# A change to a kernel

A Trainium2 kernel in Tile for eight cores. Each change is traced through the code before it is run; then its result is given, and at the end why.

## The inputs

From the reference program:

~~~python
D_MODEL = 1024
BATCH = 1
SEQ = 1024
DEPTH = 1
HEAD_DIM = 64
MIX_WIDTH = D_MODEL
A_WIDTH = MIX_WIDTH // 2
B_WIDTH = MIX_WIDTH - A_WIDTH
A_HEADS = A_WIDTH // HEAD_DIM
B_HEADS = B_WIDTH // (2 * HEAD_DIM)
DIL_PATTERNS = ((128, 1), (512, 4), (2048, 16))
BAND_BLOCK = 128
Q_BLOCK = 128
N_EXPERTS = 32
TOP_K = 4
D_FF = D_MODEL
SWIGLU_LIMIT = 7.0
SWIGLU_ALPHA = 1.702
MOE_BLOCK = 128
RMS_EPS = 1e-6
ATTN_SCALE = HEAD_DIM ** -0.5
IN_SIZES = (A_WIDTH, A_WIDTH, A_WIDTH, B_WIDTH, B_WIDTH, B_WIDTH)
IN_WIDTH = sum(IN_SIZES)
IN_SPLITS = tuple(int(v) for v in np.cumsum(IN_SIZES)[:-1])
kernel_name = 'hymba_style_dilated_diffattn_moe_block'
_drawn_inputs = setup_float32
def setup_float32(seed: int = 0) -> dict:
    key = jax.random.key(0)
    ks = jax.random.split(key, 24)
    def nrm(k, shape, scale):
        return jax.random.normal(k, shape, jnp.float32) * scale
    def gain(k, shape):
        return 1.0 + nrm(k, shape, 0.05)
    L = DEPTH
    return {
        'x': nrm(ks[0], (BATCH, SEQ, D_MODEL), 1.0),
        'c': nrm(ks[1], (BATCH, D_MODEL), 1.0),
        'w_ada': nrm(ks[2], (L, D_MODEL, 6 * D_MODEL), 0.5 * D_MODEL ** -0.5),
        'b_ada': nrm(ks[3], (L, 6 * D_MODEL), 0.02),
        'norm1_g': gain(ks[4], (L, D_MODEL)),
        'w_in': nrm(ks[5], (L, D_MODEL, IN_WIDTH), D_MODEL ** -0.5),
        'a_q_norm_g': gain(ks[6], (L, HEAD_DIM)),
        'a_k_norm_g': gain(ks[7], (L, HEAD_DIM)),
        'b_q_norm_g': gain(ks[8], (L, HEAD_DIM)),
        'b_k_norm_g': gain(ks[9], (L, HEAD_DIM)),
        'lambda_q1': nrm(ks[10], (L, HEAD_DIM), 0.1),
        'lambda_k1': nrm(ks[11], (L, HEAD_DIM), 0.1),
        'lambda_q2': nrm(ks[12], (L, HEAD_DIM), 0.1),
        'lambda_k2': nrm(ks[13], (L, HEAD_DIM), 0.1),
        'diff_norm_g': gain(ks[14], (L, 2 * HEAD_DIM)),
        'w_out': nrm(ks[15], (L, MIX_WIDTH, D_MODEL), MIX_WIDTH ** -0.5),
        'norm2_g': gain(ks[16], (L, D_MODEL)),
        'w_router': nrm(ks[17], (L, D_MODEL, N_EXPERTS), D_MODEL ** -0.5),
        'b_router': nrm(ks[18], (L, N_EXPERTS), 0.01),
        'w_gate_up': nrm(ks[19], (L, N_EXPERTS, D_MODEL, 2 * D_FF), D_MODEL ** -0.5),
        'b_gate_up': nrm(ks[20], (L, N_EXPERTS, 2 * D_FF), 0.01),
        'w_down': nrm(ks[21], (L, N_EXPERTS, D_FF, D_MODEL), D_FF ** -0.5),
        'b_down': nrm(ks[22], (L, N_EXPERTS, D_MODEL), 0.01),
    }
def setup_float32(seed=0):
    import zlib
    import numpy as np
    out = dict(_drawn_inputs(seed))
    spreads = {}
    factors = {'norm1_g': 3.248,
     'a_q_norm_g': 8.0,
     'a_k_norm_g': 8.0,
     'b_q_norm_g': 5.846,
     'b_k_norm_g': 5.38,
     'lambda_q1': 200.0,
     'lambda_q2': 72.592,
     'diff_norm_g': 4.256,
     'b_router': 15.411,
     'b_gate_up': 40.199,
     'b_down': 48.97,
     'norm2_g': 3.112,
     'lambda_k2': 8.0}
    for name, (base, spread) in spreads.items():
        noise = np.random.default_rng([zlib.crc32(name.encode()), seed]).standard_normal(out[name].shape)
        drawn = base * np.exp(spread * noise) if base else spread * noise
        out[name] = jnp.asarray(drawn.astype(out[name].dtype))
    for name, factor in factors.items():
        out[name] = (out[name] * factor).astype(out[name].dtype)
    return out
def setup_inputs():
    return {k: jnp.asarray(v).astype(jnp.bfloat16) for k, v in setup_float32(0).items()}
~~~

## The kernel

This version passes the check below.

~~~python
import numpy as np
from concourse import mybir
import concourse.bass as bass
from concourse.kernels.custom_comms import mesh
G8 = [list(range(8))]
BF = mybir.dt.bfloat16
F16 = mybir.dt.float16
F32 = mybir.dt.float32
I32 = mybir.dt.int32
AF = mybir.ActivationFunctionType
OP = mybir.AluOpType
AX = mybir.AxisListType
NEG = -60000.0
def input_shard_spec():
    ax = ("core_a", "core_b", "hbm")
    return {
        "w_ada": (None, None, ax),
        "b_ada": (None, ax),
        "w_gate_up": (None, ax, None, None),
        "b_gate_up": (None, ax, None),
        "w_down": (None, ax, None, None),
    }
def host_tables():
    i = np.arange(128)
    u = np.arange(1024)
    def lnc(d):
        c = (d >= 0) * ((d <= 128) * 1.0 + ((d % 4 == 0) & (d <= 512)) + (d % 16 == 0))
        return np.where(c > 0, np.log(np.maximum(c, 1)), NEG)
    def caus(d):
        return np.where(d >= 0, 0.0, NEG)
    t = {}
    t["tabA"] = lnc(i[:, None] - (u[None, :] - 896)).astype(np.float16)
    t["tab2A"] = np.stack([lnc(d * 128 + i[None, :] - i[:, None]) for d in range(8)], 1).reshape(128, 1024).astype(np.float16)
    tb, tb2 = [], []
    for par in range(2):
        tb.append(caus(par * 128 + i[:, None] - (u[None, :] - 768)))
        tb2.append(np.stack([caus((par - k) * 128 + i[None, :] - i[:, None]) for k in range(2)], 1).reshape(128, 256))
    t["tabB"] = np.stack(tb).astype(np.float16)
    t["tab2B"] = np.stack(tb2).astype(np.float16)
    sl = []
    for r in range(8):
        sa = 2.0 ** -(r + 1)
        sb = 2.0 ** -(2 * (r // 2 + 1))
        sl.append(np.stack([sa * u, sb * u, sb * u])[None])
    t["slrow"] = np.stack(sl).astype(np.float16)
    t["identh"] = np.eye(128).astype(np.float16)
    tri = (i[:, None] < i[None, :]).astype(np.float16)
    t["tri"] = tri
    return t
def kernel(tc, ins, outs):
    nc = tc.nc
    out = outs[0]
    pid = nc.partition_id()
    par = pid % 2
    T = {k: nc.inline_tensor(v, name="ct_" + k) for k, v in host_tables().items()}
    import contextlib
    es = contextlib.ExitStack()
    with es:
        dp = es.enter_context(tc.tile_pool(name="dram", bufs=1, space=bass.MemoryType.DRAM))
        cp = es.enter_context(tc.sbuf_pool(name="const", bufs=1))
        wp = es.enter_context(tc.sbuf_pool(name="wts", bufs=1))
        psA = es.enter_context(tc.tile_pool(name="psA", bufs=2, space=bass.MemoryType.PSUM))
        psB = es.enter_context(tc.tile_pool(name="psB", bufs=4, space=bass.MemoryType.PSUM))
        def pA(shape, dt=F32):
            return psA.tile(shape, dt, name="pa", tag="pa")
        def pB(shape, dt=F32):
            return psB.tile(shape, dt, name="pb", tag="pb")
        mm = nc.tensor.matmul
        V, S, GP = nc.vector, nc.scalar, nc.gpsimd
        hall = dp.tile([1024, 1024], F16, name="hall")
        part = dp.tile([1152, 1024], BF, name="part")
        gd = dp.tile([16, 128], F16, name="gd")
        identh = cp.tile([128, 128], F16, name="identh")
        identb = cp.tile([128, 128], BF, name="identb")
        tri = cp.tile([128, 128], F16, name="tri")
        eps = cp.tile([128, 1], F32, name="eps")
        ones16 = cp.tile([128, 128], F16, name="ones16")
        vrow = cp.tile([128, 128], BF, name="vrow")
        vcol = cp.tile([128, 128], F32, name="vcol")
        gateB = cp.tile([128, 2, 1024], F16, name="gateB")
        x2 = cp.tile([128, 1024], F32, name="x2")
        modc = cp.tile([128, 48], F32, name="modc")
        G2 = cp.tile([128, 8], F32, name="G2")
        bdn = cp.tile([32, 1024], BF, name="bdn")
        iotac = cp.tile([128, 128], F16, name="iotac")
        V.memset(eps[:], 1e-6)
        V.memset(ones16[:], 1.0)
        V.memset(vrow[:], 0.0)
        nc.sync.dma_start(out=vrow[0:8, :], in_=ins["c"][0].rearrange("(a b) -> a b", b=128))
        nc.sync.dma_start(out=identh[:], in_=T["identh"][:, :])
        ap_ = None
        loads = [("norm1_g", 8, 8), ("norm2_g", 16, 8), ("b_ada", 24, 6)]
        for nm, r0, n in loads:
            nc.sync.dma_start(out=vrow[r0:r0 + n, :], in_=ins[nm][0].rearrange("(a b) -> a b", b=128))
        nc.sync.dma_start(out=vrow[30:94, :], in_=ins["b_gate_up"][0].rearrange("e (a b) -> (e a) b", b=128))
        nc.sync.dma_start(out=vrow[94:95, :], in_=ins["diff_norm_g"][0:1, :])
        for k, nm in enumerate(["a_q_norm_g", "a_k_norm_g", "b_q_norm_g", "b_k_norm_g", "lambda_q1", "lambda_k1", "lambda_q2", "lambda_k2"]):
            nc.scalar.dma_start(out=vrow[95 + k:96 + k, 0:64], in_=ins[nm][0:1, :])
        ap = es.enter_context(contextlib.ExitStack())
        at = ap.enter_context(tc.sbuf_pool(name="att", bufs=1))
        at2 = ap.enter_context(tc.sbuf_pool(name="att2", bufs=2))
        e1s = ap.enter_context(contextlib.ExitStack())
        e1 = e1s.enter_context(tc.sbuf_pool(name="early", bufs=1))
        wada = e1.tile([128, 8, 768], BF, name="wada", tag="r2")
        wsrc = ins["w_ada"][0].rearrange("(k p) n -> p k n", p=128)
        for h in range(2):
            nc.sync.dma_start(out=wada[:, 4 * h:4 * h + 4, :], in_=wsrc[:, 4 * h:4 * h + 4, :])
        xsb = e1.tile([128, 8, 1024], BF, name="xsb")
        xsrc = ins["x"][0].rearrange("(t p) d -> p t d", p=128)
        for h in range(4):
            nc.sync.dma_start(out=xsb[:, 2 * h:2 * h + 2, :], in_=xsrc[:, 2 * h:2 * h + 2, :])
        wraw = e1.tile([128, 8, 576], BF, name="wraw")
        wi = ins["w_in"][0].rearrange("(k p) n -> p k n", p=128)
        hB = pid // 2
        nc.sync.dma_start(out=wraw[:, :, 0:64], in_=wi[:, :, bass.ds(pid * 64, 64)])
        nc.sync.dma_start(out=wraw[:, :, 64:128], in_=wi[:, :, bass.ds(pid * 64 + 512, 64)])
        nc.sync.dma_start(out=wraw[:, :, 256:320], in_=wi[:, :, bass.ds(pid * 64 + 1024, 64)])
        nc.sync.dma_start(out=wraw[:, :, 448:576], in_=wi[:, :, bass.ds(hB * 128 + 1536, 128)])
        nc.sync.dma_start(out=wraw[:, :, 128:256], in_=wi[:, :, bass.ds(hB * 128 + 2048, 128)])
        nc.sync.dma_start(out=wraw[:, :, 320:448], in_=wi[:, :, bass.ds(hB * 128 + 2560, 128)])
        kT = at.tile([65, 3, 1024], F16, name="kT")
        nc.sync.dma_start(out=kT[64:65, :, :], in_=T["slrow"][bass.ds(pid, 1), 0, :, :])
        tabA = at.tile([128, 1024], F16, name="tabA")
        tab2A = at.tile([128, 1024], F16, name="tab2A")
        tabB = e1.tile([128, 1024], F16, name="tabB")
        tab2B = at.tile([128, 256], F16, name="tab2B")
        nc.sync.dma_start(out=tabA[:], in_=T["tabA"][:, :])
        nc.sync.dma_start(out=tab2A[:], in_=T["tab2A"][:, :])
        nc.sync.dma_start(out=tabB[:], in_=T["tabB"][bass.ds(par, 1), :, :].rearrange("o p n -> p (o n)"))
        nc.sync.dma_start(out=tab2B[:], in_=T["tab2B"][bass.ds(par, 1), :, :].rearrange("o p n -> p (o n)"))
        nc.sync.dma_start(out=tri[:], in_=T["tri"][:, :])
        gu_t, dn_t = {}, {}
        def load_expert(e):
            gu = wp.tile([128, 8, 2048], BF, name="gu", tag="gu")
            dn = wp.tile([128, 8, 1024], BF, name="dn", tag="dn")
            gs = ins["w_gate_up"][0, e].rearrange("(k p) n -> p k n", p=128)
            ds_ = ins["w_down"][0, e].rearrange("(k p) n -> p k n", p=128)
            for h in range(2):
                nc.sync.dma_start(out=gu[:, 4 * h:4 * h + 4, :], in_=gs[:, 4 * h:4 * h + 4, :])
            nc.sync.dma_start(out=dn[:], in_=ds_)
            gu_t[e], dn_t[e] = gu, dn
        load_expert(0)
        wr = at.tile([128, 8, 32], BF, name="wr")
        nc.sync.dma_start(out=wr[:], in_=ins["w_router"][0].rearrange("(k p) n -> p k n", p=128))
        brr = at.tile([1, 32], BF, name="brr")
        nc.sync.dma_start(out=brr[:], in_=ins["b_router"][0:1, :])
        nc.sync.dma_start(out=bdn[:], in_=ins["b_down"][0])
        xmine = at.tile([128, 1024], BF, name="xmine")
        nc.sync.dma_start(out=xmine[:], in_=ins["x"][0, bass.ds(pid * 128, 128), :])
        pass
        V.tensor_copy(identb[:], identh[:])
        pv = pB([128, 128], BF)
        nc.tensor.transpose(pv[:], vrow[:], identb[:])
        V.tensor_copy(vcol[:], pv[:])
        sc = at.tile([128, 8], F32, name="sc")
        S.activation(sc[:], vcol[:, 0:8], AF.Exp, scale=-1.0)
        V.tensor_scalar_add(sc[:], sc[:], 1.0)
        V.reciprocal(sc[:], sc[:])
        V.tensor_tensor(out=sc[:], in0=sc[:], in1=vcol[:, 0:8], op=OP.mult)
        c2 = at.tile([128, 8, 2], F16, name="c2")
        V.tensor_copy(c2[:, :, 0], sc[:])
        V.tensor_tensor(out=c2[:, :, 1], in0=sc[:], in1=c2[:, :, 0], op=OP.subtract)
        pm = pB([128, 6, 2])
        for j in range(6):
            for k in range(8):
                mm(pm[:, j, :], lhsT=wada[:, k, j * 128:(j + 1) * 128], rhs=c2[:, k, :], start=(k == 0), stop=(k == 7))
        mloc = at.tile([128, 6], F32, name="mloc")
        V.tensor_reduce(out=mloc[:], in_=pm[:], axis=AX.X, op=OP.add)
        V.tensor_tensor(out=mloc[:], in0=mloc[:], in1=vcol[:, 24:30], op=OP.add)
        mesh.tile_mesh_allgather_device(tc, modc[:].rearrange("p (r f) -> p r f", r=8), mloc[:], "R p f -> S p R f", replica_groups=G8)
        G1 = at.tile([128, 8], F32, name="G1")
        V.scalar_tensor_tensor(out=G1[:], in0=modc[:, 8:16], scalar=1.0, in1=vcol[:, 8:16], op0=OP.add, op1=OP.mult)
        V.scalar_tensor_tensor(out=G2[:], in0=modc[:, 32:40], scalar=1.0, in1=vcol[:, 16:24], op0=OP.add, op1=OP.mult)
        sh16 = at.tile([128, 16], F16, name="sh16")
        V.tensor_copy(sh16[:, 0:8], modc[:, 0:8])
        V.tensor_copy(sh16[:, 8:16], modc[:, 24:32])
        ws = e1.tile([128, 8, 576], F16, name="ws", tag="r2")
        for k in range(8):
            V.tensor_scalar_mul(ws[:, k, :], wraw[:, k, :], G1[:, k:k + 1])
        ssx = at.tile([128, 8], F32, name="ssx")
        rstd = at.tile([128, 8], F32, name="rstd")
        xT = e1.tile([128, 8, 1024], BF, name="xT")
        for t in range(8):
            jk = at2.tile([128, 1024], BF, name="jk", tag="jk")
            S.activation(jk[:], xsb[:, t, :], AF.Square, accum_out=ssx[:, t:t + 1])
            pt = pB([128, 8, 128], BF)
            for k in range(8):
                nc.tensor.transpose(pt[:, k, :], xsb[:, t, k * 128:(k + 1) * 128], identb[:])
            V.tensor_copy(xT[:, :, t * 128:(t + 1) * 128], pt[:])
        S.activation(rstd[:], ssx[:], AF.Ln, bias=eps[:], scale=1.0 / 1024)
        S.activation(rstd[:], rstd[:], AF.Exp, scale=-0.5)
        rstdq = at.tile([128, 4], F32, name="rstdq")
        V.tensor_copy(rstdq[:].unsqueeze(2), rstd[:].rearrange("p (s two) -> p s two", two=2)[:, :, bass.ds(par, 1)])
        bB = e1.tile([128, 576], F32, name="bB")
        pb1 = pB([128, 448])
        for k in range(8):
            mm(pb1[:], lhsT=sh16[:, k:k + 1].to_broadcast([128, 128]), rhs=wraw[:, k, 0:448], start=(k == 0), stop=(k == 7))
        S.copy(bB[:, 0:448], pb1[:])
        pb2 = pB([128, 128])
        for k in range(8):
            mm(pb2[:], lhsT=sh16[:, k:k + 1].to_broadcast([128, 128]), rhs=wraw[:, k, 448:576], start=(k == 0), stop=(k == 7))
        S.copy(bB[:, 448:576], pb2[:])
        gq = at.tile([128, 2], F32, name="gq")
        V.scalar_tensor_tensor(out=gq[:, 0:1], in0=vcol[:, 95:96], scalar=0.125, in1=vcol[:, 96:97], op0=OP.mult, op1=OP.mult)
        V.scalar_tensor_tensor(out=gq[:, 1:2], in0=vcol[:, 97:98], scalar=0.125, in1=vcol[:, 98:99], op0=OP.mult, op1=OP.mult)
        ones32 = at.tile([128, 128], F32, name="ones32")
        V.memset(ones32[:], 1.0)
        lp = at.tile([128, 2], F32, name="lp")
        V.tensor_tensor(out=lp[:, 0:1], in0=vcol[:, 99:100], in1=vcol[:, 100:101], op=OP.mult)
        V.tensor_tensor(out=lp[:, 1:2], in0=vcol[:, 101:102], in1=vcol[:, 102:103], op=OP.mult)
        pl = pB([128, 2])
        mm(pl[:], lhsT=ones32[:], rhs=lp[:], start=True, stop=True)
        le = at.tile([128, 2], F32, name="le")
        S.activation(le[:], pl[:], AF.Exp)
        nlam = at.tile([128, 1], F32, name="nlam")
        V.scalar_tensor_tensor(out=nlam[:], in0=le[:, 1:2], scalar=-0.2, in1=le[:, 0:1], op0=OP.add, op1=OP.subtract)
        qTa = at.tile([65, 1024], F16, name="qTa")
        qTb = at.tile([65, 2, 512], F16, name="qTb")
        vA = at.tile([128, 8, 65], F16, name="vA")
        vB = at.tile([128, 8, 129], F16, name="vB")
        V.memset(qTa[64:65, :], 1.0)
        V.memset(qTb[64:65, :, :], 1.0)
        V.memset(vA[:, :, 64:65], 1.0)
        V.memset(vB[:, :, 128:129], 1.0)
        def headnorm(ps, rs, c0, n, qn):
            w = n * 64
            tq = at2.tile([128, 256], F32, name="tq", tag="tq")
            V.scalar_tensor_tensor(out=tq[:, :w], in0=ps, scalar=rs, in1=bB[:, c0:c0 + w], op0=OP.mult, op1=OP.add)
            sq = at2.tile([128, 256], F32, name="sq", tag="sq")
            S.activation(sq[:, :w], tq[:, :w], AF.Square)
            s4 = at2.tile([128, 4], F32, name="s4", tag="s4")
            V.tensor_reduce(out=s4[:, :n], in_=sq[:, :w].rearrange("p (a b) -> p a b", b=64), axis=AX.X, op=OP.add)
            S.activation(s4[:, :n], s4[:, :n], AF.Ln, bias=eps[:], scale=1.0 / 64)
            S.activation(s4[:, :n], s4[:, :n], AF.Exp, scale=-0.5)
            V.tensor_tensor(out=qn[:, :w].rearrange("p (a b) -> p a b", b=64), in0=tq[:, :w].rearrange("p (a b) -> p a b", b=64),
                            in1=s4[:, :n].unsqueeze(2).to_broadcast([128, n, 64]), op=OP.mult)
        for t in range(8):
            tk = slice(t * 128, (t + 1) * 128)
            pp = pB([128, 448])
            for k in range(8):
                mm(pp[:], lhsT=xT[:, k, tk], rhs=ws[:, k, 0:448], start=(k == 0), stop=(k == 7))
            V.scalar_tensor_tensor(out=vA[:, t, 0:64], in0=pp[:, 256:320], scalar=rstd[:, t:t + 1], in1=bB[:, 256:320], op0=OP.mult, op1=OP.add)
            V.scalar_tensor_tensor(out=vB[:, t, 0:128], in0=pp[:, 320:448], scalar=rstd[:, t:t + 1], in1=bB[:, 320:448], op0=OP.mult, op1=OP.add)
            qn = at2.tile([128, 256], F16, name="qn", tag="qn")
            headnorm(pp[:, 0:256], rstd[:, t:t + 1], 0, 4, qn)
            pt = pB([64, 4, 128], F16)
            for j in range(4):
                nc.tensor.transpose(pt[:, j, :], qn[:, j * 64:(j + 1) * 64], identh[:])
            V.tensor_scalar_mul(qTa[0:64, tk], pt[:, 0, :], gq[0:64, 0:1])
            S.copy(kT[0:64, :, tk], pt[:, 1:4, :])
        for s in range(4):
            pp = pB([128, 128])
            for k in range(8):
                mm(pp[:], lhsT=xT[:, k, bass.ds(par * 128 + s * 256, 128)], rhs=ws[:, k, 448:576], start=(k == 0), stop=(k == 7))
            qn = at2.tile([128, 256], F16, name="qn", tag="qn")
            headnorm(pp[:], rstdq[:, s:s + 1], 448, 2, qn)
            pt = pB([64, 2, 128], F16)
            for j in range(2):
                nc.tensor.transpose(pt[:, j, :], qn[:, j * 64:(j + 1) * 64], identh[:])
            V.tensor_scalar_mul(qTb[0:64, :, s * 128:(s + 1) * 128], pt[:], gq[0:64, 1:2])
        e2 = ap.enter_context(tc.sbuf_pool(name="late", bufs=1))
        wout = e2.tile([128, 8, 1024], BF, name="wout")
        nc.sync.dma_start(out=wout[:], in_=ins["w_out"][0].rearrange("(k p) n -> p k n", p=128))
        zt = e2.tile([128, 1024], BF, name="zt")
        GP.memset(zt[:], 0.0)
        nc.sync.dma_start(out=part[:].rearrange("(a p) n -> p a n", p=128), in_=zt[:].unsqueeze(1).to_broadcast([128, 9, 1024]))
        mx = at.tile([128, 16], F32, name="mx")
        r16 = at.tile([128, 16], F16, name="r16")
        def attend(q, ki, nb, tab, tab2, col, vt, vw):
            n = nb * 128
            p1 = pA([128, 1024])
            for c in range(0, n, 512):
                w = min(512, n - c)
                mm(p1[:, c:c + w], lhsT=q, rhs=kT[:, ki, c:c + w], start=True, stop=True)
            jk = at2.tile([128, 1024], BF, name="jk", tag="jk")
            V.tensor_tensor_reduce(out=jk[:, :n], in0=p1[:, :n], in1=tab, scale=1.0, scalar=-1e30, op0=OP.add, op1=OP.max, accum_out=mx[:, col:col + 1])
            V.tensor_scalar_mul(r16[:, col:col + 1], mx[:, col:col + 1], -1.0)
            p2 = pA([128, 8, 128])
            for b in range(nb):
                m2 = tab2(b)
                mm(p2[:, b, :], lhsT=kT[:, ki, b * 128:(b + 1) * 128], rhs=q, start=True, stop=False)
                if m2 is not None:
                    mm(p2[:, b, :], lhsT=identh[:], rhs=m2, start=False, stop=False)
                mm(p2[:, b, :], lhsT=r16[:, col:col + 1].to_broadcast([128, 128]), rhs=identh[:], start=False, stop=True)
            PT = at2.tile([128, 8, 128], F16, name="PT", tag="PT")
            S.activation(PT[:, :nb, :], p2[:, :nb, :], AF.Exp)
            po = pB([128, 129])
            for b in range(nb):
                mm(po[:, :vw], lhsT=PT[:, b, :], rhs=vt[:, b, :], start=(b == 0), stop=(b == nb - 1))
            return po
        sendA = e2.tile([128, 8, 64], F16, name="sendA")
        recvA = e2.tile([128, 8, 64], F16, name="recvA")
        sendB = e2.tile([128, 8, 128], F16, name="sendB")
        recvB = e2.tile([128, 8, 128], F16, name="recvB")
        for qb in range(8):
            po = attend(qTa[:, qb * 128:(qb + 1) * 128], 0, qb + 1, tabA[:, 896 - 128 * qb:1024],
                        lambda b: tab2A[:, (qb - b) * 128:(qb - b + 1) * 128], qb, vA, 65)
            rc = at2.tile([128, 1], F32, name="rc", tag="rc")
            V.reciprocal(rc[:], po[:, 64:65])
            V.tensor_scalar_mul(sendA[:, qb, :], po[:, 0:64], rc[:])
        mesh.tile_mesh_alltoall_device(tc, recvA[:], sendA[:], "R p S f -> S p R f", replica_groups=G8)
        mhalf = at.tile([128, 1], F32, name="mhalf")
        V.memset(mhalf[:], -0.5)
        for s in range(4):
            pos = []
            for c in range(2):
                pos.append(attend(qTb[:, c, s * 128:(s + 1) * 128], 1 + c, 2 * s + 2, tabB[:, 768 - 256 * s:1024],
                                  lambda b: tab2B[:, (b - 2 * s) * 128:(b - 2 * s + 1) * 128] if b >= 2 * s else None, 8 + 2 * s + c, vB, 129))
            rc = at2.tile([128, 2], F32, name="rc2", tag="rc2")
            V.reciprocal(rc[:, 0:1], pos[0][:, 128:129])
            V.reciprocal(rc[:, 1:2], pos[1][:, 128:129])
            V.tensor_tensor(out=rc[:, 1:2], in0=rc[:, 1:2], in1=nlam[:], op=OP.mult)
            o0 = at2.tile([128, 128], F32, name="o0", tag="o0")
            V.tensor_scalar_mul(o0[:], pos[0][:, 0:128], rc[:, 0:1])
            od = at2.tile([128, 128], F32, name="od", tag="od")
            V.scalar_tensor_tensor(out=od[:], in0=pos[1][:, 0:128], scalar=rc[:, 1:2], in1=o0[:], op0=OP.mult, op1=OP.add)
            ss = at2.tile([128, 1], F32, name="ss", tag="ss")
            V.scalar_tensor_tensor(out=o0[:], in0=od[:], scalar=1.0 / 128, in1=od[:], op0=OP.mult, op1=OP.mult, accum_out=ss[:])
            V.tensor_scalar_add(ss[:], ss[:], 1e-6)
            rs = at2.tile([128, 1], F32, name="rs", tag="rs")
            GP.tensor_tensor(out=rs[:], in0=ss[:], in1=mhalf[:], op=OP.pow)
            V.tensor_scalar_mul(sendB[:, 2 * s, :], od[:], rs[:])
            V.tensor_scalar_mul(sendB[:, 2 * s + 1, :], od[:], rs[:])
        mesh.tile_mesh_alltoall_device(tc, recvB[:], sendB[:], "R p S f -> S p R f", replica_groups=G8)
        pg = pB([16, 128])
        identf = e2.tile([128, 128], F32, name="identf")
        V.tensor_copy(identf[:], identh[:])
        mg = at.tile([128, 16], F32, name="mg")
        V.tensor_copy(mg[:, 0:8], modc[:, 16:24])
        V.tensor_copy(mg[:, 8:16], modc[:, 40:48])
        nc.tensor.transpose(pg[:], mg[:], identf[:])
        gr = at.tile([16, 128], F16, name="gr")
        V.tensor_copy(gr[:], pg[:])
        nc.scalar.dma_start(out=gd[:], in_=gr[:])
        nc.scalar.dma_start(out=gateB[:], in_=gd[:].rearrange("(o a) b -> o (a b)", o=1).to_broadcast([128, 2048]).rearrange("p (a b) -> p a b", a=2))
        wrs = at.tile([128, 8, 32], F16, name="wrs")
        V.tensor_tensor(out=wrs[:], in0=wr[:], in1=G2[:].unsqueeze(2).to_broadcast([128, 8, 32]), op=OP.mult)
        pr = pB([128, 32])
        for k in range(8):
            mm(pr[:], lhsT=sh16[:, 8 + k:9 + k].to_broadcast([128, 128]), rhs=wr[:, k, :], start=(k == 0), stop=False)
        mm(pr[:], lhsT=ones16[0:1, :], rhs=brr[:], start=False, stop=True)
        rB = at.tile([128, 32], F32, name="rB")
        V.tensor_copy(rB[:], pr[:])
        dg = at.tile([128, 1], F32, name="dg")
        V.tensor_scalar_mul(dg[:], vcol[:, 94:95], 0.8)
        oT = e2.tile([128, 8, 128], F16, name="oT")
        ptA = pB([128, 4, 128], F16)
        for j in range(4):
            nc.tensor.transpose(ptA[:, j, :], recvA[:, 2 * j:2 * j + 2, :].rearrange("p a b -> p (a b)"), identh[:])
        V.tensor_copy(oT[:, 0:4, :], ptA[:])
        rb4 = e2.tile([128, 4, 128], F16, name="rb4")
        V.tensor_copy(rb4[:].unsqueeze(2), recvB[:].rearrange("p (h two) d -> p h two d", two=2)[:, :, bass.ds(par, 1), :])
        ptB = pB([128, 4, 128], F16)
        for j in range(4):
            nc.tensor.transpose(ptB[:, j, :], rb4[:, j, :], identh[:])
        V.tensor_scalar_mul(oT[:, 4:8, :], ptB[:], dg[:])
        pmx = pA([128, 1024])
        for h in range(2):
            for k in range(8):
                mm(pmx[:, h * 512:(h + 1) * 512], lhsT=oT[:, k, :], rhs=wout[:, k, h * 512:(h + 1) * 512], start=(k == 0), stop=(k == 7))
        V.tensor_tensor(out=x2[:], in0=pmx[:], in1=gateB[:, 0, :], op=OP.mult)
        V.tensor_tensor(out=x2[:], in0=x2[:], in1=xmine[:], op=OP.add)
        s2 = at.tile([128, 1], F32, name="s2")
        jk = at2.tile([128, 1024], BF, name="jk", tag="jk")
        S.activation(jk[:], x2[:], AF.Square, accum_out=s2[:])
        S.activation(s2[:], s2[:], AF.Ln, bias=eps[:], scale=1.0 / 1024)
        S.activation(s2[:], s2[:], AF.Exp, scale=-0.5)
        hn = e2.tile([128, 1024], F16, name="hn")
        V.tensor_scalar_mul(hn[:], x2[:], s2[:])
        hT = e2.tile([128, 8, 128], F16, name="hT")
        pth = pB([128, 8, 128], F16)
        for k in range(8):
            nc.tensor.transpose(pth[:, k, :], hn[:, k * 128:(k + 1) * 128], identh[:])
        V.tensor_copy(hT[:], pth[:])
        plg = pB([128, 32])
        for k in range(8):
            mm(plg[:], lhsT=hT[:, k, :], rhs=wrs[:, k, :], start=(k == 0), stop=(k == 7))
        lg = at.tile([128, 32], F32, name="lg")
        V.tensor_tensor(out=lg[:], in0=plg[:], in1=rB[:], op=OP.add)
        t8 = at.tile([128, 8], F32, name="t8")
        V.max(t8[:], lg[:])
        nm = at.tile([128, 1], F32, name="nm")
        V.tensor_scalar_mul(nm[:], t8[:, 0:1], -1.0)
        ex = at.tile([128, 32], F32, name="ex")
        S.activation(ex[:], lg[:], AF.Exp, bias=nm[:])
        gt = cp.tile([128, 32], F32, name="gt")
        gs = at.tile([128, 1], F32, name="gs")
        V.scalar_tensor_tensor(out=gt[:], in0=lg[:], scalar=t8[:, 3:4], in1=ex[:], op0=OP.is_ge, op1=OP.mult, accum_out=gs[:])
        V.reciprocal(gs[:], gs[:])
        V.tensor_scalar_mul(gt[:], gt[:], gs[:])
        gall = cp.tile([128, 8, 32], F32, name="gall")
        mesh.tile_mesh_allgather_device(tc, gall[:], gt[:], "R p f -> S p R f", replica_groups=G8)
        mesh.tile_mesh_allgather_device(tc, hall[:], hn[:], "R p f -> S (R p) f", replica_groups=G8)
        base = x2
        pgt = pB([32, 128])
        nc.tensor.transpose(pgt[:], gt[:], identf[:])
        gtT = at.tile([32, 128], F16, name="gtT")
        V.tensor_copy(gtT[:], pgt[:])
        pbd = pA([128, 1024])
        for h in range(2):
            mm(pbd[:, h * 512:(h + 1) * 512], lhsT=gtT[:], rhs=bdn[:, h * 512:(h + 1) * 512], start=True, stop=True)
        bt = e2.tile([128, 1024], F32, name="bt")
        V.tensor_tensor(out=bt[:], in0=pbd[:], in1=gateB[:, 1, :], op=OP.mult)
        V.tensor_tensor(out=base[:], in0=x2[:], in1=bt[:], op=OP.add)
        rt = e2
        Gm = rt.tile([128, 8, 4], F32, name="Gm")
        V.tensor_copy(Gm[:], gall[:, :, bass.ds(pid * 4, 4)])
        Mk = rt.tile([128, 8, 4], F16, name="Mk")
        V.tensor_scalar(Mk[:], Gm[:], 0.0, None, op0=OP.is_gt)
        pos = pB([128, 8, 4])
        mm(pos[:].rearrange("p a b -> p (a b)"), lhsT=tri[:], rhs=Mk[:].rearrange("p a b -> p (a b)"), start=True, stop=False)
        for r in range(7):
            mm(pos[:, r + 1:8, :], lhsT=ones16[:], rhs=Mk[:, r:r + 1, :].to_broadcast([128, 7 - r, 4]), start=False, stop=(r == 6))
        posi = rt.tile([128, 32], I32, name="posi")
        V.tensor_copy(posi[:], pos[:].rearrange("p a b -> p (a b)"))
        hii = rt.tile([128, 32], I32, name="hii")
        loi = rt.tile([128, 32], I32, name="loi")
        V.tensor_scalar(hii[:], posi[:], 7, None, op0=OP.arith_shift_right)
        V.tensor_scalar(loi[:], posi[:], 127, None, op0=OP.bitwise_and)
        hif = rt.tile([128, 32], F32, name="hif")
        lof = rt.tile([128, 32], F32, name="lof")
        V.tensor_copy(hif[:], hii[:])
        V.tensor_copy(lof[:], loi[:])
        GP.iota(iotac[:], [[1, 128]], base=0, channel_multiplier=0, allow_small_or_imprecise_dtypes=True)
        tk1 = rt.tile([128, 8], F32, name="tk1")
        GP.iota(tk1[:], [[128, 8]], base=1, channel_multiplier=1, allow_small_or_imprecise_dtypes=True)
        tokM = rt.tile([128, 8, 4], F32, name="tokM")
        V.tensor_tensor(out=tokM[:], in0=Mk[:], in1=tk1[:].unsqueeze(2).to_broadcast([128, 8, 4]), op=OP.mult)
        hi1 = rt.tile([128, 32, 8], F16, name="hi1")
        V.tensor_tensor(out=hi1[:], in0=hif[:].unsqueeze(2).to_broadcast([128, 32, 8]),
                        in1=iotac[:, 0:8].unsqueeze(1).to_broadcast([128, 32, 8]), op=OP.is_equal)
        hv = rt.tile([128, 32, 2, 8], F16, name="hv")
        V.tensor_tensor(out=hv[:, :, 0, :], in0=hi1[:], in1=tokM[:].rearrange("p a b -> p (a b)").unsqueeze(2).to_broadcast([128, 32, 8]), op=OP.mult)
        V.tensor_tensor(out=hv[:, :, 1, :], in0=hi1[:], in1=Gm[:].rearrange("p a b -> p (a b)").unsqueeze(2).to_broadcast([128, 32, 8]), op=OP.mult)
        oh = rt.tile([128, 32, 128], F16, name="oh")
        for j in range(32):
            V.tensor_scalar(oh[:, j, :], iotac[:], lof[:, j:j + 1], None, op0=OP.is_equal)
        ptb = pB([128, 4, 2, 8])
        for e in range(4):
            for r in range(8):
                mm(ptb[:, e, :, :].rearrange("p a b -> p (a b)"), lhsT=oh[:, r * 4 + e, :], rhs=hv[:, r * 4 + e, :, :].rearrange("p a b -> p (a b)"), start=(r == 0), stop=(r == 7))
        tb = rt.tile([128, 4, 2, 8], F32, name="tb")
        V.tensor_copy(tb[:], ptb[:])
        gslot = cp.tile([128, 4, 8], F32, name="gslot")
        V.tensor_copy(gslot[:], tb[:, :, 1, :])
        dummy = rt.tile([128, 1], F32, name="dummy")
        GP.iota(dummy[:], [[0, 1]], base=1025, channel_multiplier=1, allow_small_or_imprecise_dtypes=True)
        inv = rt.tile([128, 4, 8], F32, name="inv")
        V.tensor_scalar(inv[:], tb[:, :, 0, :], 0.5, dummy[:], op0=OP.is_lt, op1=OP.mult)
        V.tensor_tensor(out=inv[:], in0=inv[:], in1=tb[:, :, 0, :], op=OP.add)
        isc = cp.tile([128, 4, 8], I32, name="isc")
        V.tensor_scalar_add(isc[:], inv[:], -1.0)
        iga = cp.tile([128, 4, 8], I32, name="iga")
        V.tensor_scalar(iga[:], tb[:, :, 0, :], -1.0, 0.0, op0=OP.add, op1=OP.max)
        ap.close()
        mp = es.enter_context(tc.sbuf_pool(name="moe", bufs=2))
        sh2 = modc
        for e in range(4):
            if e >= 1:
                load_expert(e)
            gu, dn = gu_t[e], dn_t[e]
            XT = mp.tile([128, 8, 256], F16, name="XT", tag="XT")
            for c in range(2):
                xg = mp.tile([128, 1024], F16, name="xg", tag="xg")
                GP.indirect_dma_start(out=xg[:], out_offset=None, in_=hall[:], in_offset=bass.IndirectOffsetOnAxis(ap=iga[:, e, c:c + 1], axis=0))
                px = pB([128, 8, 128], F16)
                for k in range(8):
                    nc.tensor.transpose(px[:, k, :], xg[:, k * 128:(k + 1) * 128], identh[:])
                for k in range(8):
                    V.tensor_scalar(XT[:, k, c * 128:(c + 1) * 128], px[:, k, :], G2[:, k:k + 1], modc[:, 24 + k:25 + k], op0=OP.mult, op1=OP.add)
            act = mp.tile([128, 8, 256], F16, name="act", tag="act")
            for m in range(8):
                pgu = pA([128, 2, 256])
                for h in range(2):
                    for k in range(8):
                        mm(pgu[:, h, :], lhsT=gu[:, k, h * 1024 + m * 128:h * 1024 + (m + 1) * 128], rhs=XT[:, k, :], start=(k == 0), stop=(k == 7))
                bg = vcol[:, 30 + e * 16 + m:31 + e * 16 + m]
                bu = vcol[:, 38 + e * 16 + m:39 + e * 16 + m]
                g = mp.tile([128, 256], F32, name="g", tag="g")
                V.tensor_scalar(g[:], pgu[:, 0, :], bg, 7.0, op0=OP.add, op1=OP.min)
                sg = mp.tile([128, 256], F32, name="sg", tag="sg")
                S.activation(sg[:], g[:], AF.Silu, scale=1.702)
                u = mp.tile([128, 256], F32, name="u", tag="u")
                V.tensor_scalar(u[:], pgu[:, 1, :], bu, 7.0, op0=OP.add, op1=OP.min)
                V.tensor_scalar(u[:], u[:], -7.0, 1.0, op0=OP.max, op1=OP.add)
                V.scalar_tensor_tensor(out=act[:, m, :], in0=u[:], scalar=1.0 / 1.702, in1=sg[:], op0=OP.mult, op1=OP.mult)
            for c in range(2):
                py = pA([128, 1024])
                for h in range(2):
                    for k in range(8):
                        mm(py[:, h * 512:(h + 1) * 512], lhsT=act[:, k, c * 128:(c + 1) * 128], rhs=dn[:, k, h * 512:(h + 1) * 512], start=(k == 0), stop=(k == 7))
                yb = mp.tile([128, 1024], BF, name="yb", tag="yb")
                V.scalar_tensor_tensor(out=yb[:], in0=py[:], scalar=gslot[:, e, c:c + 1], in1=gateB[:, 1, :], op0=OP.mult, op1=OP.mult)
                GP.indirect_dma_start(out=part[:], out_offset=bass.IndirectOffsetOnAxis(ap=isc[:, e, c:c + 1], axis=0), in_=yb[:], in_offset=None, compute_op=OP.add)
        rsum = mp.tile([128, 1024], BF, name="rsum")
        mesh.tile_mesh_reducescatter_device(tc, rsum[:], part[0:1024, :], "R (S p) n -> S p n", replica_groups=G8, op=OP.add)
        fin = mp.tile([128, 1024], BF, name="fin")
        V.tensor_tensor(out=fin[:], in0=rsum[:], in1=base[:], op=OP.add)
        fall = mp.tile([128, 8, 1024], BF, name="fall")
        mesh.tile_mesh_allgather_device(tc, fall[:], fin[:], "R p f -> S p R f", replica_groups=G8)
        nc.sync.dma_start(out=out[0].rearrange("(r p) f -> p r f", p=128), in_=fall[:])
~~~

## The check

Each version is built for the chip and then run in the instruction-level simulator with its race detector on. The run must end, and the outputs must be finite and agree with the reference within bounds. A version can fail by a data race, a semaphore race, a deadlock, NaN or inf, wrong values, a read of memory that it has not written, or a refusal by the build. The simulator fills memory that was never written with NaN and refuses most reads of bytes that still belong to an earlier tile. Tile gives a tile its slot at its first write; tiles of one tag take their slots in the order in which the code first writes them, while other ready work may be reordered; a deadlock over slots is found when the kernel is built. The race detector takes semaphore waits and drains, with what follows from them, as order. Queue order serves between TensorE's matmuls and transposes, except in the row-tile case below; on another engine it does not order a compute instruction's write after an earlier compute instruction's read, whatever the distance. It also counts as data races, when nothing orders them, two engines on one PSUM bank and 32-partition quadrant, reads included; two matmuls from different row tiles of one tiling mode into one bank and quadrant; and two Pool instructions in which different Q7 cores both read or both write the same 16 partitions, the cores being counted from each operand's start partition. A wait on an engine's compute instruction covers its earlier compute instructions. Most reads of SBUF or PSUM bytes last written under another tensor's name are refused, padding included.

## Change 1, to the kernel above

~~~diff
--- before.py
+++ after.py
@@ -258,6 +258,7 @@
             for j in range(2):
                 nc.tensor.transpose(pt[:, j, :], qn[:, j * 64:(j + 1) * 64], identh[:])
             V.tensor_scalar_mul(qTb[0:64, :, s * 128:(s + 1) * 128], pt[:], gq[0:64, 1:2])
+        e1s.close()
         e2 = ap.enter_context(tc.sbuf_pool(name="late", bufs=1))
         wout = e2.tile([128, 8, 1024], BF, name="wout")
         nc.sync.dma_start(out=wout[:], in_=ins["w_out"][0].rearrange("(k p) n -> p k n", p=128))
~~~

### Trace

1. The diff has one hunk. It inserts `e1s.close()` after the four-trip query loop that fills `qTb` and before `e2 = ap.enter_context(tc.sbuf_pool(name="late", bufs=1))`. The pool `early` holds tag `r2` (`wada`, then `ws`), `xsb`, `wraw`, `tabB`, `xT` and `bB`. The next pool, `late`, can now take the same bytes. No shape, index, semaphore or PSUM tag changes in the text.

2. Is the nesting legal? `ap` holds `att`, `att2` and then `e1s`; `early` is the last SBUF pool entered on that stack, so closing it pops the top. `ap.close()` later meets an empty `e1s`, which does nothing. This closes as a stack question.

3. Are all tiles of `early` finished with at the close?
   - `wada` is last read by the `pm` matmuls.
   - `xsb` is last read by the square and transposes that make `xT`.
   - `wraw` is last read by the `pb2` matmuls.
   - `xT` and `ws` are last read by `rhs=ws[:, k, 448:576]`, in trip s=3.
   - `bB` is last read in that trip's `headnorm`.

   All of these stand above the new line. They close.

4. `tabB` is different. It is made by `tabB = e1.tile([128, 1024], F16, name="tabB")` and loaded once. Its readers stand below the close: `attend(qTb[...], 1 + c, 2 * s + 2, tabB[:, 768 - 256 * s:1024], ...)`. At s=0 the slice is 768:1024, at s=1 it is 512:1024, and at s=3 it is 0:1024. That makes eight reads through `in1=tab`, all after `early` has been given back. Its neighbours `tabA`, `tab2A` and `tab2B` come from `at` and stay live.

5. Would the bytes simply be overwritten? In order of declaration, `early` is 12288 (`r2`), 16384 (`xsb`), 9216 (`wraw`), then `tabB` at 37888 to 39936. `late` starts with `wout` 16384, `zt` 2048, `sendA` and `recvA` 1024 each, and `sendB` and `recvB` 2048 each, reaching 24576. On that layout the attention tiles miss `tabB`; `hi1`, `hv` and `oh` would reach it only after routing. Plain corruption of the mask during attention is therefore not shown.

6. What orders the handover? Tile makes a tile's release depend on all its accessors, so the release of `tabB` depends on the B-side `V.tensor_tensor_reduce` calls, although they are traced after the close. If the region passes to `late` only when every tile of `early` is released, the first writes of `wout`, `zt` and `sendA` wait for those eight reads.

7. Can the B reads run before `sendA` is written? Take the A loop by hand.
   - `psB` has four slots under tag `pb`. The `po` of qb=0..3 fill them. Each is freed only after `V.tensor_scalar_mul(sendA[:, qb, :], ...)`, which needs a `late` slot.
   - The `po` of qb=4 therefore waits, and `PT` of qb=4 and qb=5 stay held in the two slots of that tag.
   - The exponential of qb=6 cannot get a `PT`, so its `p2` stays in one of the two `pa` slots.
   - The `p1` of qb=7 passes through the other slot, and then its `p2` takes that slot and waits for `PT`.
   - The first B-side `p1` finds no `pa` slot.

   So the first reader of `tabB` waits for `sendA`, `sendA` waits for `late`, and `late` waits for the release of `tabB`. The cycle closes.

8. Could reordering avoid it? Tiles of one tag are first written in code order, so the B-side `p1` cannot overtake the A-side `pa` tiles. Even if it could, `p2`, `PT` and `po` obey the same order. Reordering does not break the cycle.

9. Space falls, since `late` no longer stacks above `early`, and no operand changes engine or memory. The Trainium skill's SBUF page puts about 208 KiB per partition at the kernel's disposal on trn2; this edit moves the total down. No refusal for space follows.

10. The finding is a tile used after its pool is closed. With release tied to the later readers and the region handed over as a whole, the build meets a slot cycle on every schedule. The printed lines do not show how a closed pool's bytes are handed over. A handover tile by tile could let the kernel run, by step 5, and a direct check on closed tiles would refuse it. The forecast is a deadlock found during the build's scheduling, with `tabB` as the tile that cannot be released.

Verdict before the run: it deadlocks (chance of passing: 12 in 100).

### Result

The version deadlocked.

~~~text
concourse.bass_interp.DeadlockException: Deadlock detected!
Tile gu_1819 (needed by I-1821, InstDMACopy from kernel.py::139) is waiting for a slot of tag 'gu' (without tag= or offset=, a tile's tag is its name) of pool 'wts' (bufs=1); all of that tag's slots are held by gu_184.
Tile dn_1820 (needed by I-1823, InstDMACopy from kernel.py::140) is waiting for a slot of tag 'dn' (without tag= or offset=, a tile's tag is its name) of pool 'wts' (bufs=1); all of that tag's slots are held by dn_185.
Tile rc_816 (needed by I-817, InstReciprocal from kernel.py::300) is waiting for a slot of tag 'rc' (without tag= or offset=, a tile's tag is its name) of pool 'att2' (bufs=2); all of that tag's slots are held by rc_772, rc_792.
Tile pb_871 (needed by I-872, InstMatmult from kernel.py::290) is waiting for a slot of tag 'pb' (without tag= or offset=, a tile's tag is its name) of pool 'psB' (bufs=4); all of that tag's slots are held by pb_770, pb_789, pb_812, pb_839.
Tile PT_945 (needed by I-946, InstActivation from kernel.py::287) is waiting for a slot of tag 'PT' (without tag= or offset=, a tile's tag is its name) of pool 'att2' (bufs=2); all of that tag's slots are held by PT_869, PT_905.
Tile pa_1011 (needed by I-1012, InstMatmult from kernel.py::275) is waiting for a slot of tag 'pa' (without tag= or offset=, a tile's tag is its name) of pool 'psA' (bufs=2); all of that tag's slots are held by pa_923, pa_964.
If the tiles on a line above must be live at the same time, raise bufs= for their tag or give some of them another tag.
Core 0, ins I-744, BassTilePoolBoundary (release boundary of pool early) from kernel.py::261 deadlocked waiting for instruction I-1200, InstCustomDveAnt from kernel.py::277 to complete in instruction I-744
Core 0, ins I-744, BassTilePoolBoundary (release boundary of pool early) from kernel.py::261 deadlocked waiting for instruction I-1125, InstCustomDveAnt from kernel.py::277 to complete in instruction I-744
[cut]
~~~

## Trying a fix

Steps 4, 6 and 7 found this fault. I-744, the release boundary of `early`, waits for I-1200 and I-1125 at `kernel.py::277`, the reduces likely reading `tabB`; the message is cut there. `tabB` must come from a pool that outlives the B loop, as `at` does.

~~~diff
--- before.py
+++ after.py
@@ -123,5 +123,5 @@
         tabA = at.tile([128, 1024], F16, name="tabA")
         tab2A = at.tile([128, 1024], F16, name="tab2A")
-        tabB = e1.tile([128, 1024], F16, name="tabB")
+        tabB = at.tile([128, 1024], F16, name="tabB")
         tab2B = at.tile([128, 256], F16, name="tab2B")
         nc.sync.dma_start(out=tabA[:], in_=T["tabA"][:, :])
~~~

Every remaining tile of `early` is last read above the close, so its boundary no longer waits for attention. `at` grows by 2048 bytes per partition and `early` falls to 56576, which exceeds what `late` needs, so the peak stays below that of the unchanged kernel. The new risk is `recvA` and `recvB`, which peers write, now lying on bytes of `early`; the exchange must hold them until the boundary. That risk looks small. Chance of passing: 90 in 100.

The patched version passed the check.

The run confirms that the slot cycle is gone; the patched version was not run on a chip. The patch cures the fault and keeps the early close, giving up only the early return of the 2048 bytes of `tabB`. "`tabB` must come from a pool that outlives the B loop" is too strong: making `sendA`, `recvA`, `sendB` and `recvB` tiles of `at` is another place to mend, by the code.

## Why change 1 failed

The message gives the first half of the rule: the boundary of a closed pool waits for readers of its tiles that are written after the close. The second half, that the next pool's tiles in the closed pool's region wait for that boundary, is not in the printed lines; the `rc` and `pb` slots held ahead of the write of `sendA`, and the patch that passed, bear it out. Slots of one tag go in code order, so the later reads cannot pass the held work. Before the change `early` was not closed ahead of attention, and `sendA` waited for no read of `tabB`.

On a chip. The build stops while the instructions are being ordered, so no program exists and nothing reaches a chip.

The trace in hindsight. The forecast was right, and by the true cause. Step 7 decided it, though it left out `rc`, which blocks at qb=2. Step 5 is false in one detail: "`hi1`, `hv` and `oh` would reach it". On its own dense layout `hi1` ends at 24576 + 13280 = 37856, 32 bytes below `tabB` at 37888; `hv` is the first to reach it. Steps 6 and 10 left open whether the region is handed over as a whole. The boundary I-744, with the `rc` and `pb` slots held ahead of the write of `sendA` and the patch that passed, bears out that it is, and the message shows also that no direct check on closed pools refused the build. The patched version moves only `tabB` and passes, which bears out step 4.

To carry over. When a pool close is moved up, list each tile of that pool still used below it, then check whether those uses wait, through data or shared slots, for work that writes into a later pool that takes the closed pool's bytes.
